# A change to a kernel

A Trainium2 kernel in raw Bass. Each change is traced through the code before it is run; then its result is given, and at the end why.

## The inputs

From the reference program:

~~~python
D_MODEL = 1024
BATCH = 1
SEQ = 512
DEPTH = 1
CHUNK = 64
D_MIX = D_MODEL
D_CONV = D_MIX // 2
CONV_WIDTH = 31
D_GLA_V = D_MIX - D_CONV
GLA_HEADS = 4
GLA_DV = D_GLA_V // GLA_HEADS
GLA_DK = GLA_DV // 2
D_GLA_K = GLA_HEADS * GLA_DK
GATE_RANK = 16
GATE_TAU = 16.0
SPLIT_SIZES = (D_CONV, D_CONV, D_GLA_K, D_GLA_K, D_GLA_V, D_GLA_V, GATE_RANK)
IN_COLS = sum(SPLIT_SIZES)
N_EXPERTS = 16
N_GROUPS = 4
EXPERTS_PER_GROUP = N_EXPERTS // N_GROUPS
TOP_K = 2
D_EXPERT = 704
EPS = 1e-6
kernel_name = 'hybrid_conv_gla_groupmoe_adaln_block'
_drawn_inputs = setup_inputs
def setup_inputs(seed: int = 0) -> dict:
    key = jax.random.key(seed)
    ks = jax.random.split(key, 24)
    f32 = jnp.float32
    nrm = lambda k, shape, s: jax.random.normal(k, shape, f32) * s
    return {
        'x': nrm(ks[0], (BATCH, SEQ, D_MODEL), 1.0),
        'c': nrm(ks[1], (BATCH, D_MODEL), 1.0),
        'w_ada': nrm(ks[2], (DEPTH, D_MODEL, 6 * D_MODEL), 0.3 * D_MODEL ** -0.5),
        'b_ada': nrm(ks[3], (DEPTH, 6 * D_MODEL), 0.05),
        'g_pre_mix': 1.0 + nrm(ks[4], (DEPTH, D_MODEL), 0.05),
        'g_post_mix': 1.0 + nrm(ks[5], (DEPTH, D_MODEL), 0.05),
        'g_pre_ffn': 1.0 + nrm(ks[6], (DEPTH, D_MODEL), 0.05),
        'g_post_ffn': 1.0 + nrm(ks[7], (DEPTH, D_MODEL), 0.05),
        'w_in': nrm(ks[8], (DEPTH, D_MODEL, IN_COLS), D_MODEL ** -0.5),
        'w_dw': nrm(ks[9], (DEPTH, CONV_WIDTH, D_CONV), CONV_WIDTH ** -0.5),
        'b_dw': nrm(ks[10], (DEPTH, D_CONV), 0.02),
        'conv_ln_g': 1.0 + nrm(ks[11], (DEPTH, D_CONV), 0.05),
        'conv_ln_b': nrm(ks[12], (DEPTH, D_CONV), 0.02),
        'w_gate_up': nrm(ks[13], (DEPTH, GATE_RANK, D_GLA_K), GATE_RANK ** -0.5),
        'b_gate': nrm(ks[14], (DEPTH, D_GLA_K), 0.1),
        'gla_norm_g': 1.0 + nrm(ks[15], (DEPTH, GLA_DV), 0.05),
        'w_out': nrm(ks[16], (DEPTH, D_MIX, D_MODEL), D_MIX ** -0.5),
        'w_router': nrm(ks[17], (D_MODEL, N_EXPERTS), D_MODEL ** -0.5),
        'b_router': nrm(ks[18], (N_EXPERTS,), 0.01),
        'w1': nrm(ks[19], (DEPTH, N_EXPERTS, D_MODEL, D_EXPERT), D_MODEL ** -0.5),
        'w3': nrm(ks[20], (DEPTH, N_EXPERTS, D_MODEL, D_EXPERT), D_MODEL ** -0.5),
        'w2': nrm(ks[21], (DEPTH, N_EXPERTS, D_EXPERT, D_MODEL), D_EXPERT ** -0.5),
    }
def setup_inputs(seed=0):
    import zlib
    import numpy as np
    out = dict(_drawn_inputs(seed))
    spreads = {}
    factors = {'g_post_ffn': 6.358,
     'b_dw': 5.876,
     'conv_ln_g': 3.377,
     'conv_ln_b': 4.726,
     'b_gate': 3.09,
     'gla_norm_g': 3.901}
    for name, (base, spread) in spreads.items():
        noise = np.random.default_rng([zlib.crc32(name.encode()), seed]).standard_normal(out[name].shape)
        drawn = base * np.exp(spread * noise) if base else spread * noise
        out[name] = __import__('jax').numpy.asarray(drawn.astype(out[name].dtype))
    for name, factor in factors.items():
        out[name] = (out[name] * factor).astype(out[name].dtype)
    return out
~~~

## The kernel

This version passes the check below. Parts that the changes do not touch are left out, as marked.

~~~python
import concourse.bass as bass
from concourse import mybir
P = 128
BANK = 512
T, D = 512, 1024
NT, KD = T // P, D // P
CONV, WIDTH = 512, 31
NC = CONV // P
HEADS, DK, DV, CHUNK = 4, 64, 128, 64
QK = HEADS * DK
NCH = T // CHUNK
RANK, TAU = 16, 16.0
UNIT = 256
EXPERTS, GROUPS, F = 16, 4, 704
FULL, LAST = F // P, F % P
F2 = F // 2
BLOCK = 128
# ... lines 18 to 20 left out
def build(nc, x, c, w_ada, b_ada, g_pre_mix, g_post_mix, g_pre_ffn, g_post_ffn, w_in, w_dw, b_dw,
# ... lines 22 to 27 left out
    def at(name, shape, dt, offset):
        return nc.alloc_sbuf_tensor_at(name, list(shape), dt, offset=base + 4 * offset).ap()
    PIECE = 2 * F
    RAW, SPLIT = 0, KD * PIECE + 6 * D
# ... lines 32 to 34 left out
    ada_w = at("ada_w", [P, 2, KD, BANK], f32, RAW)
    w_o = at("w_o", [P, KD, D], f32, RAW)
    w_i = at("w_i", [P, 2, KD, UNIT], f32, RAW + 8192)
    o = RAW + 12288
    ada_sum = at("ada_sum", [P, 2, BANK], f32, o)
# ... lines 40 to 45 left out
    h2 = at("h2", [P, NT, D], f32, o)
# ... lines 47 to 50 left out
    dwT = at("dwT", [P, NC, WIDTH], f32, o + 640)
# ... lines 52 to 60 left out
    wo_hi = at("wo_hi", [P, KD, D], f32r, SPLIT)
    wo_lo = at("wo_lo", [P, KD, D], f32r, SPLIT + 8192)
    gate1 = at("gate1", [P, D], f32, SPLIT + 16384)
    o = KEEP
    ident = at("ident", [P, P], f32, o)
    ones = at("ones", [P, P], f32, o + 128)
    later = at("later", [P, P], f32, o + 256)
    w_r = at("w_r", [P, KD, EXPERTS], f32, o + 256)
    before = at("before", [P, P], bf16, o + 384)
# ... lines 70 to 72 left out
    small, o = {}, 0
# ... lines 74 to 77 left out
        small[name] = smalls[:, o:o + n]
# ... lines 79 to 87 left out
    x2 = at("x2", [P, NT, D], f32, o)
    soft_l = at("soft_l", [P, NT, QK], f32, o)
    soft_m = at("soft_m", [P, NT, QK], f32, o + 1024)
    o_sq = at("o_sq", [P, 2, BANK], f32, o + 2048)
    sig = at("sig", [P, 2, BANK], f32, o + 2048)
    o_std = at("o_std", [P, 2, BANK], f32, o + 3072)
    h_tmp = at("h_tmp", [P, 2, BANK], f32, o + 3072)
    o += 4096
# ... lines 96 to 105 stand in the diff
    x_hi = at("x_hi", [P, KD, P], f32r, o + 2048)
    x_lo = at("x_lo", [P, KD, P], f32r, o + 3072)
    o += 5120
    xhat = at("xhat", [P, NT, D], f32, o)
    conv = at("conv", [P, NC, T], f32, o)
    conv_lo = at("conv_lo", [P, NC, T], f32r, o)
    uT = at("uT", [P, NC, WIDTH - 1 + T], f32, o + 2048)
# ... lines 113 to 129 left out
    psum = nc.alloc_psum_tensor("psum", [P, 8 * BANK], f32).ap()
    def bank(b, n=1):
        return psum[:, b * BANK:(b + n) * BANK]
    H1 = psum[:, 0:2 * BANK].rearrange("p (b n) -> p b n", b=2)[:, :, 0:F2]
    H3 = psum[:, 2 * BANK:4 * BANK].rearrange("p (b n) -> p b n", b=2)[:, :, 0:F2]
    TB, YB = 4, 6
# ... lines 136 to 141 left out
    x_v = x[0].rearrange("(t p) d -> p t d", p=P)
    out_v = out[0].rearrange("(t p) d -> p t d", p=P)
    w1_v = w1[0].rearrange("e (k p) f -> e p k f", p=P)
    w3_v = w3[0].rearrange("e (k p) f -> e p k f", p=P)
# ... lines 146 to 152 stand in the diff
    w_out_in, rows_in, w_r_in, lr_in = map(sem, ("w_out_in", "rows_in", "w_r_in", "lr_in"))
# ... lines 154 to 160 stand in the diff
        sem, ("unit_mm", "unit_ok", "z_mm", "gate_parts", "soft_ok", "later_mm"))
    decay_ok, kdec_ok, upd_mm, state_ok, tap_ok = map(sem, ("decay_ok", "kdec_ok", "upd_mm", "state_ok", "tap_ok"))
    mean_mm, cent_ok, csq_ok, var_mm, cstd_ok, cnorm_ok, yconv_ok = map(
        sem, ("mean_mm", "cent_ok", "csq_ok", "var_mm", "cstd_ok", "cnorm_ok", "yconv_ok"))
    o_mm, osq_ok, osum_mm, ostd_ok, ygla_ok = map(sem, ("o_mm", "osq_ok", "osum_mm", "ostd_ok", "ygla_ok"))
    y_mm, yss_ok, ystd_ok, x2_ok, x2ss_ok, x2std_ok, h2_ok = map(
        sem, ("y_mm", "yss_ok", "ystd_ok", "x2_ok", "x2ss_ok", "x2std_ok", "h2_ok"))
    h2T_up, h2T_a, h2T_v, logit_mm, exp_ok, exp_in, mask_ok, rank_mm, pos_ok = map(
        sem, ("h2T_up", "h2T_a", "h2T_v", "logit_mm", "exp_ok", "exp_in", "mask_ok", "rank_mm", "pos_ok"))
    zero_ok, cleared, cleared_more, scattered = map(sem, ("zero_ok", "cleared", "cleared_more", "scattered"))
    eps_ok, xr_ok = map(sem, ("eps_ok", "xr_ok"))
    act_step, pool_step, dve_step = map(sem, ("act_step", "pool_step", "dve_step"))
# ... lines 173 to 182 left out
    def reach(eng, s, value):
        if not isinstance(value, int) or value > 0:
            eng.wait_ge(s, value)
    def chain(eng, s):
        n = [0]
        def link(ins):
            ins.then_inc(s, 1)
            n[0] += 1
            eng.wait_ge(s, n[0])
# ... lines 192 to 197 left out
    UNITS = ([("conv", j, (j * P, CONV + j * P)) for j in range(NC)]
             + [("kv", 0, (2 * CONV + QK,)), ("kv", 1, (V0,)), ("kv", 2, (V0 + UNIT,)), ("q", 0, (2 * CONV,)),
                ("g", 0, (G0,)), ("g", 1, (G0 + UNIT,))])
    NU = len(UNITS)
    LR0 = G0 + HEADS * DV
# ... lines 203 to 208 stand in the diff
                        ("hot0", (NT, EXPERTS)), ("hot1", (NT, EXPERTS)), ("kmax", (2, NT)), ("w", (2, NT)),
                        ("sum", (2, NT)), ("m32", (NT, EXPERTS // 2))):
        n = shape[0] * shape[1]
        part = rt[:, o:o + n].rearrange("p (a b) -> p a b", a=shape[0])
        R[name] = part
# ... lines 214 to 218 left out
    with block:
        @block.sync
        def _(sp):
            row = 0
            for src, n in ((b_ada, 48), (g_pre_mix, 8)):
# ... lines 224 to 231 stand in the diff
                        sp.wait_ge(biased, b - 5)
                    sp.dma_start(ada_bias[0:1, b % 2, :], b_ada[0:1, b * BANK:(b + 1) * BANK]).then_inc(bias_in[b % 2], 16)
            def unit(u):
                starts = UNITS[u][2]
                n = UNIT // len(starts)
                if u >= 2:
                    sp.wait_ge(wi_lo_ok, u - 1)
# ... lines 239 to 261 stand in the diff
                    at_ = raw13[:, 2 * g:2 * g + 2]
                    sp.dma_start(at_[:, :, 0:F], w1_v[e, :, 2 * g:2 * g + 2, :]).then_inc(raw13_in[g], 16)
                    sp.dma_start(at_[:, :, F:], w3_v[e, :, 2 * g:2 * g + 2, :]).then_inc(raw13_in[g], 16)
            def down(i, e):
                for g in range(3):
                    reach(sp, lo2_ok, 6 * (i - 1) + 2 * (g + 1))
                    if g < 2:
                        sp.dma_start(raw2[:, 2 * g:2 * g + 2], w2_v[e, :, 2 * g:2 * g + 2, :]).then_inc(raw2_in[g], 32)
# ... lines 270 to 279 stand in the diff
            def one_pass(i0):
                up(i0 + 1, 1)
                down(i0, 0)
                with sp.Fori(2, EXPERTS) as e:
# ... lines 284 to 298 left out
        def _(gp):
# ... lines 300 to 322 left out
            gp.affine_select(out=small["half"][:, 1:2], in_=small["half"][:, 1:2], compare_op=ALU.is_ge, fill=0.0,
                             base=-CHUNK, pattern=[[0, 1]], channel_multiplier=1).then_inc(consts, 1)
            gp.wait_ge(cols_ok, 1)
            gp.memset(zero, 0.0).then_inc(zero_ok, 1)
            gp.wait_ge(zero_ok, 1)
            def low(u):
                gp.wait_ge(wi_hi_ok, u + 1)
# ... lines 330 to 336 stand in the diff
            low(0)
            gp.wait_ge(lrw_ok, 1)
# ... lines 339 to 348 stand in the diff
            gp.wait_ge(ada_mm, 12)
            gp.memset(k_dec[0:CHUNK, :, 1, :], 0.0).then_inc(pool_step, 1)
# ... lines 351 to 353 left out
            gp.wait_ge(decay_ok, 1)
            gp.tensor_tensor(k_dec[0:CHUNK, :, 0, :], kv[0:CHUNK, :, 0:QK], soft_m[0:CHUNK], ALU.mult).then_inc(kdec_ok, 1)
# ... lines 356 to 365 stand in the diff
                gp.wait_ge(zero_ok, 2)
                with gp.Fori(EXPERTS, ROUNDS * EXPERTS) as b:
# ... lines 368 to 424 left out
        def _(act):
# ... lines 426 to 430 left out
            act.dma_start(dw_rows, w_dw[0]).then_inc(par_in, 16)
# ... lines 432 to 434 left out
            act.dma_start(gate1, g_post_mix.broadcast_to((P, D))).then_inc(rows_in, 16)
            act.dma_start(gate2, g_post_ffn.broadcast_to((P, D))).then_inc(rows_in, 16)
# ... lines 437 to 444 stand in the diff
            act.wait_ge(xr_ok, 1)
            for t in range(NT):
                nc.scalar.activation(xhat[:, t], x_rows[:, t], ACT.Copy, scale=small["xr"][:, t:t + 1]).then_inc(xhat_ok, 1)
            for k in range(KD):
                act.wait_ge(tmp_ok, k + 1)
                nc.scalar.activation(hT_hi[:, k], h_tmp[:, k % 2], ACT.Copy).then_inc(hT_a, 1)
# ... lines 451 to 459 left out
            for u, (what, i, _) in enumerate(UNITS):
# ... lines 461 to 464 left out
                if what == "conv":
                    reach(act, u_ok, i - 1)
                    nc.scalar.activation(sig[:, i % 2], b[:, BANK:], ACT.Sigmoid).then_inc(sig_ok, 1)
                    if i == NC - 1:
# ... lines 469 to 478 stand in the diff
                    nc.scalar.activation(qT.rearrange("p m n -> p (m n)"), b, ACT.Copy, scale=DK ** -0.5).then_inc(unit_ok, 1)
                else:
                    nc.scalar.activation(gT[:, 2 * i:2 * i + 2].rearrange("p m n -> p (m n)"), b, ACT.Silu).then_inc(unit_ok, 1)
                if (what, i) == ("kv", 2):
                    act.wait_ge(z_mm, 1)
                    z = bank(2 * PAIR["z"], 2).rearrange("p (t n) -> p t n", t=NT)
                    link(nc.scalar.activation(soft_l, z, ACT.Abs))
# ... lines 486 to 523 stand in the diff
                act.wait_ge(yss_ok, t + 1)
                nc.scalar.activation(small["ystd"][:, t:t + 1], small["yss"][:, t:t + 1], ACT.Sqrt, scale=1.0 / D,
                                     bias=small["eps"]).then_inc(ystd_ok, 1)
                act.wait_ge(x2_ok, 2 * t + 2)
                nc.scalar.activation(junk, x2[:, t], ACT.Square, accum_out=small["x2ss"][:, t:t + 1]).then_inc(x2ss_ok, 1)
# ... lines 529 to 537 stand in the diff
                g = p // 2
                if p % 2 == 0:
                    act.wait_ge(raw13_in[g], 32 * (i + 1))
                reach(act, fed13, KD * i + p - 3)
                nc.scalar.activation(hi13[:, p % 4], raw13[:, p], ACT.Copy).then_inc(hi13_ok, 1)
# ... lines 543 to 614 left out
            def root(t):
# ... lines 616 to 618 left out
                nc.scalar.activation(small["fstd"][:, t:t + 1], small["fss"][:, t:t + 1], ACT.Sqrt, scale=1.0 / D,
                                     bias=small["eps"]).then_inc(f_std, 1)
# ... lines 621 to 627 left out
        def _(dve):
            v = nc.vector
            link = chain(dve, dve_step)
            v.memset(small["eps"], EPS).then_inc(eps_ok, 1)
            dve.wait_ge(cols_up, 1)
            link(v.tensor_copy(dwT, bank(7)[:, 128:256].rearrange("p (j n) -> p j n", j=NC)[:, :, 0:WIDTH]))
            v.tensor_copy(small["par"][:, 0:77], bank(7)[:, 0:77]).then_inc(cols_ok, 1)
# ... lines 635 to 641 stand in the diff
                    ins = v.scalar_tensor_tensor(out=s, in0=ada_w[:, b % 2, k], scalar=small["csil"][:, k:k + 1],
                                                 in1=s, op0=ALU.mult, op1=ALU.add)
                    if k < KD - 1:
                        link(ins)
                ins.then_inc(ada_summed, 1)
            def ada_row(r):
                dve.wait_ge(ada_mm, 5 + r)
                what, h = r // 2, slice(r % 2 * BANK, (r % 2 + 1) * BANK)
                b = bank(6 + r % 2)
                if r == 0:
                    dve.wait_ge(rows_in, 96)
                if what == 0:
                    v.tensor_tensor(gate1[:, h], b, gate1[:, h], ALU.mult).then_inc(ada_taken, 1)
                elif what == 1:
                    v.tensor_copy(shift2[:, h], b).then_inc(ada_taken, 1)
                elif what == 2:
                    v.scalar_tensor_tensor(out=scale2[:, h], in0=b, scalar=1.0, in1=scale2[:, h], op0=ALU.add,
# ... lines 659 to 669 stand in the diff
            v.scalar_tensor_tensor(out=small["A1"], in0=small["modc"][:, 8:16], scalar=1.0, in1=small["par"][:, 48:56],
                                   op0=ALU.add, op1=ALU.mult).then_inc(mod1_ok, 1)
# ... lines 672 to 675 left out
            for k in range(KD):
                dve.wait_ge(xT_up, k + 1)
                reach(dve, hT_v, k - 1)
                v.tensor_scalar(h_tmp[:, k % 2], bank(k), small["A1"][:, k:k + 1], small["B1"][:, k:k + 1], ALU.mult,
                                ALU.add).then_inc(tmp_ok, 1)
# ... lines 681 to 683 left out
            link(v.memset(uT[:, :, 0:WIDTH - 1], 0.0))
# ... lines 685 to 714 stand in the diff
                dve.wait_ge(upd_mm, n + 1)
                u = bank(6 + n % 2)
                for p in range(2):
                    for h in range(2):
                        rows = slice(h * DK, (h + 1) * DK)
                        src = u[rows, p * QK + h * DV:p * QK + (h + 1) * DV]
                        if n == 0:
                            v.tensor_copy(state[rows, n, p], src).then_inc(state_ok, 1)
                        else:
                            dve.wait_ge(state_ok, 4 * (n - 1) + 2 * p + h + 1)
# ... lines 725 to 735 stand in the diff
            dve.wait_ge(cstd_ok, 1)
            link(v.reciprocal(o_std[:, 0], o_std[:, 0]))
# ... lines 738 to 771 stand in the diff
            dve.wait_ge(exp_ok, 1)
            link(v.tensor_reduce(R["a"], R["p"], AX.X, ALU.add))
            link(v.reciprocal(R["a"], R["a"]))
            link(v.tensor_tensor(R["p"], R["p"], wide(R["a"]), ALU.mult))
            link(v.tensor_tensor(R["sel"], R["p"], small["brow"].unsqueeze(1).broadcast_to(E4), ALU.add))
# ... lines 777 to 849 left out
            def one_pass(i0):
# ... lines 851 to 882 left out
                he_low(i)
# ... lines 884 to 890 stand in the diff
            with dve.If(over > threshold):
                with dve.Fori(1, ROUNDS) as r:
                    one_pass(dve.snap(r * EXPERTS))
            def mix(t):
                dve.wait_ge(f_m1, t + 1)
                v.scalar_tensor_tensor(out=mixed[:, t], in0=back[:, t, 1], scalar=small["wts"][:, NT + t:NT + t + 1],
                                       in1=mixed[:, t], op0=ALU.mult, op1=ALU.add).then_inc(f_mix, 1)
# ... lines 898 to 910 left out
        def _(pe):
            mm = nc.tensor.matmul
# ... lines 913 to 915 left out
            for j in range(NC):
                last = nc.tensor.transpose(bank(7)[:, 128 + 32 * j:128 + 32 * j + WIDTH], dw_rows[:, j * P:(j + 1) * P],
                                           ident[0:WIDTH, 0:WIDTH])
            last.then_inc(cols_up, 1)
            def x_up(k):
                for t in range(NT):
                    if k == 0:
# ... lines 923 to 946 stand in the diff
                    for t in range(NT):
                        for k in range(KD):
# ... lines 949 to 954 stand in the diff
                        for k in range(KD):
                            if u == 0:
                                pe.wait_ge(hT_v, k + 1)
                            mm(bank(b + m), wi_hi[:, s, k, cols], hT_hi[:, k], start=k == 0, stop=False)
                            mm(bank(b + m), wi_hi[:, s, k, cols], hT_lo[:, k], start=False, stop=False)
# ... lines 960 to 973 stand in the diff
            for t in range(NT):
                for k in range(KD):
                    for n, (h, w) in enumerate(((hT_hi, lr_hi), (hT_hi, lr_lo), (hT_lo, lr_hi))):
                        last = mm(b[:, t * RANK:(t + 1) * RANK], h[:, k, t * P:(t + 1) * P], w[:, k],
# ... lines 978 to 994 stand in the diff
                last = mm(bank(2 * PAIR["z"], 2)[:, t * QK:(t + 1) * QK], lrT[:, t * P:(t + 1) * P], w_up, start=True, stop=True)
# ... lines 996 to 1020 stand in the diff
                for p in range(2):
                    last = mm(bank(6 + n % 2)[:, p * QK:(p + 1) * QK], k_dec[:, n // 2, n % 2, p * P:(p + 1) * P],
# ... lines 1023 to 1032 stand in the diff
                    pe.wait_ge(state_ok, 4 * n + 4)
# ... lines 1034 to 1072 stand in the diff
                mm(dst, before, R["mask"][:, t], start=True, stop=t == 0)
                for s in range(t):
                    mm(dst, ones_b, R["mask"][:, s], start=False, stop=s == t - 1)
            for s in range(NT):
                last = mm(bank(1)[:, NT * EXPERTS:(NT + 1) * EXPERTS], ones_b, R["mask"][:, s], start=s == 0, stop=s == NT - 1)
            last.then_inc(rank_mm, 1)
            def turn_x(i):
                pe.wait_ge(xe_in, 16 * (i + 1))
                reach(pe, helo_ok, i - 1)
                for k in range(KD):
                    last = nc.tensor.transpose(bank(TB, 2)[:, k * P:(k + 1) * P], xe[:, k * P:(k + 1) * P], ident)
                last.then_inc(xeT_up, 1)
            def first(i):
                pe.wait_ge(xhl_ok, 2 * i + 2)
                reach(pe, he_ok, i)
                for p in range(KD):
                    pe.wait_ge(lo13_ok, KD * i + p + 1)
                    for n, (s, w) in enumerate(((x_hi, hi13), (x_hi, lo13), (x_lo, hi13))):
                        for b in range(4):
                            last = mm(bank(b)[:, 0:F2], s[:, p], w[:, p % 4, b * F2:(b + 1) * F2],
# ... lines 1093 to 1152 left out
~~~

## The check

Each version is built for the chip and then run in the instruction-level simulator with its race detector on. The run must end, and the outputs must be finite and agree with the reference within bounds. A version can fail by a data race, a semaphore race, a deadlock, NaN or inf, wrong values, a read of memory that it has not written, or a refusal by the build. The simulator fills memory that was never written with NaN and refuses most reads of bytes that still belong to an earlier tile.

## Change 1, to the kernel above

~~~diff
--- before.py
+++ after.py
@@ -96,10 +96,10 @@
     x_rows = at("x_rows", [P, NT, D], f32, o)
     kv = at("kv", [P, NT, 3 * QK], f32, o)
     g_hi = at("g_hi", [P, HEADS, T], f32r, o)
-    y_tmp = at("y_tmp", [P, D], f32, o + 2048)
     gT = at("gT", [P, HEADS, T], f32, o + 3072)
     g_lo = at("g_lo", [P, HEADS, T], f32r, o + 3072)
-    h2T = at("h2T", [P, KD, T], f32, o)
+    h2T = at("h2T", [P, NT, KD, P], f32, o)
+    y_tmp = at("y_tmp", [P, D], f32, o + 4096)
     zero_more = at("zero_more", [P, 256], f32, o + 4096)
     xe = at("xe", [P, D], f32, o)
     xeT = at("xeT", [P, KD, P], f32, o + 1024)
@@ -146,7 +146,8 @@
     w2_v = w2[0, :, 0:FULL * P, :].rearrange("e (k p) d -> e p k d", p=P)
     def sem(name):
         return nc.alloc_semaphore(name)
-    x_in, par_in, consts, cols_up, cols_ok = map(sem, ("x_in", "par_in", "consts", "cols_up", "cols_ok"))
+    par_in, consts, cols_up, cols_ok = map(sem, ("par_in", "consts", "cols_up", "cols_ok"))
+    x_in = [sem(f"x_in{t}") for t in range(NT)]
     ada_in = [sem(f"ada_in{i}") for i in range(2)]
     bias_in = [sem(f"bias_in{i}") for i in range(2)]
     ada_summed, ada_mm, ada_taken = map(sem, ("ada_summed", "ada_mm", "ada_taken"))
@@ -154,7 +155,8 @@
     wi_in = [sem(f"wi_in{i}") for i in range(2)]
     wi_hi_ok, wi_lo_ok, wo_hi_ok, wo_lo_ok, lrw_ok, biased = map(
         sem, ("wi_hi_ok", "wi_lo_ok", "wo_hi_ok", "wo_lo_ok", "lrw_ok", "biased"))
-    yhi_ok, ylo_ok, tmp_ok, lr_mm, lrT_mm, x_ag = map(sem, ("yhi_ok", "ylo_ok", "tmp_ok", "lr_mm", "lrT_mm", "x_ag"))
+    yhi_ok, ylo_ok, tmp_ok, lr_mm, lrT_mm = map(sem, ("yhi_ok", "ylo_ok", "tmp_ok", "lr_mm", "lrT_mm"))
+    x_again = [sem(f"x_again{i}") for i in range(2)]
     xhat_ok, xT_up, mod1_ok, hT_a, hT_v = map(sem, ("xhat_ok", "xT_up", "mod1_ok", "hT_a", "hT_v"))
     conv_mm, sig_ok, u_ok = map(sem, ("conv_mm", "sig_ok", "u_ok"))
     unit_mm, unit_ok, z_mm, gate_parts, soft_ok, later_mm = map(
@@ -203,6 +205,7 @@
     PAIR = {("conv", 0): 0, ("conv", 1): 1, ("conv", 2): 2, ("conv", 3): 0, "lr": 1, ("kv", 0): 2, ("kv", 1): 0,
             ("kv", 2): 1, "z": 2, ("q", 0): 0, ("g", 0): 1, "later": 2, ("g", 1): 0}
     O_BANK = [4, 5, 0, 1]
+    GLA_FIRST = [*range(NC, KD), *range(NC)]
     R = {}
     o = 0
     for name, shape in (("sh", (NT, EXPERTS)), ("p", (NT, EXPERTS)), ("sel", (NT, EXPERTS)), ("q", (4, NT * GROUPS)),
@@ -224,8 +227,10 @@
                 sp.dma_start(par_rows[row:row + n, :], src.rearrange("o (r q) -> (o r) q", q=P)).then_inc(par_in, 16)
                 row += n
             def ada(b):
-                if b >= 2:
-                    sp.wait_ge(ada_summed, b - 1)
+                if 2 <= b < 6:
+                    sp.wait_ge(ada_mm, b - 1)
+                elif b >= 6:
+                    sp.wait_ge(ada_summed, b - 5)
                 sp.dma_start(ada_w[:, b % 2], w_ada_v[:, :, b * BANK:(b + 1) * BANK]).then_inc(ada_in[b % 2], 16)
                 if b >= 4:
                     if b >= 6:
@@ -239,23 +244,28 @@
                 for m, c0 in enumerate(starts):
                     sp.dma_start(w_i[:, u % 2, :, m * n:(m + 1) * n], w_in_v[:, :, c0:c0 + n]).then_inc(
                         wi_in[u % 2], 32 // len(starts))
-            ada(0)
-            ada(1)
-            sp.dma_start(x_rows, x_v).then_inc(x_in, 16)
-            ada(2)
-            ada(3)
+            for t in range(NT):
+                sp.dma_start(x_rows[:, t], x_v[:, t]).then_inc(x_in[t], 16)
+            for b in range(4):
+                ada(b)
             unit(0)
             sp.dma_start(w_lr, w_in_v[:, :, LR0:LR0 + RANK]).then_inc(lr_in, 16)
             unit(1)
-            for i in range(8):
-                ada(4 + i)
-                unit(2 + i)
-            sp.wait_ge(zero_ok, 1)
+            ada(4)
+            ada(5)
+            for u, blocks in ((2, (6,)), (3, (7,)), (4, (8, 9)), (5, (10,)), (6, (11,))):
+                unit(u)
+                for b in blocks:
+                    ada(b)
             for q in range(4):
+                if q < 3:
+                    unit(7 + q)
+                else:
+                    sp.wait_ge(ada_summed, 8)
+                    sp.dma_start(w_o, w_out[0].rearrange("(k p) n -> p k n", p=P)).then_inc(w_out_in, 16)
+                sp.wait_ge(zero_ok, 1)
                 sp.dma_start(table[0:EXPERTS, :, q * 256:(q + 1) * 256].rearrange("b p d -> p b d"),
                              zero.unsqueeze(1).broadcast_to((P, EXPERTS, 256))).then_inc(cleared, 16)
-            sp.wait_ge(ada_summed, 12)
-            sp.dma_start(w_o, w_out[0].rearrange("(k p) n -> p k n", p=P)).then_inc(w_out_in, 16)
             def up(i, e):
                 for g in range(4):
                     reach(sp, lo13_ok, KD * (i - 1) + 2 * (g + 1))
@@ -270,10 +280,13 @@
                     else:
                         sp.dma_start(raw2[:, 4], w2_v[e, :, 4, :]).then_inc(raw2_in[g], 16)
                         sp.dma_start(raw2[0:LAST, 5], w2[0, e, FULL * P:, :]).then_inc(raw2_in[g], 16)
+            sp.wait_ge(kdec_ok, 2)
+            sp.dma_start(x2[:, 0:2], x_v[:, 0:2]).then_inc(x_again[0], 16)
             sp.wait_ge(wo_lo_ok, KD)
             up(0, 0)
             sp.wait_ge(ygla_ok, HEADS)
-            sp.dma_start(x2, x_v).then_inc(x_ag, 16)
+            sp.wait_ge(cnorm_ok, NC)
+            sp.dma_start(x2[:, 2:4], x_v[:, 2:4]).then_inc(x_again[1], 16)
             sp.wait_ge(scattered, 32 * NT)
             sp.wait_ge(cleared, 64)
             sp.wait_ge(tap_ok, NC * WIDTH)
@@ -330,7 +343,7 @@
                 gp.tensor_tensor(wi_lo[:, u % 2], w_i[:, u % 2], wi_hi[:, u % 2].bitcast(f32), ALU.subtract).then_inc(wi_lo_ok, 1)
                 gp.wait_ge(wi_lo_ok, u + 1)
             def bias(r):
-                gp.wait_ge(ada_summed, 5 + r)
+                gp.wait_ge(ada_summed, 1 + r)
                 gp.wait_ge(bias_in[r % 2], 16 * (r // 2 + 1))
                 gp.tensor_tensor(ada_sum[0:1, r % 2], ada_sum[0:1, r % 2], ada_bias[0:1, r % 2], ALU.add).then_inc(biased, 1)
                 gp.wait_ge(biased, r + 1)
@@ -339,10 +352,11 @@
             gp.tensor_tensor(lr_lo, w_lr, lr_hi.bitcast(f32), ALU.subtract).then_inc(lrw_ok, 1)
             gp.wait_ge(lrw_ok, 2)
             low(1)
-            for r in range(8):
-                low(2 + r)
-                bias(r)
-                if r == 6:
+            for u in range(2, NU):
+                low(u)
+                for r in {2: (0, 1), 3: (2,), 4: (3, 4), 5: (5,), 6: (6, 7)}.get(u, ()):
+                    bias(r)
+                if u == 8:
                     gp.wait_ge(gate_parts, 1)
                     gp.tensor_tensor(soft_l, soft_l, soft_m, ALU.add).then_inc(soft_ok, 1)
                     gp.wait_ge(soft_ok, 1)
@@ -356,10 +370,10 @@
             gp.wait_ge(kdec_ok, 1)
             gp.tensor_tensor(k_dec[CHUNK:P, :, 1, :], kv[CHUNK:P, :, 0:QK], soft_m[CHUNK:P], ALU.mult).then_inc(kdec_ok, 1)
             gp.wait_ge(kdec_ok, 2)
-            for k in range(KD):
-                gp.wait_ge(wo_hi_ok, k + 1)
+            for n, k in enumerate(GLA_FIRST):
+                gp.wait_ge(wo_hi_ok, n + 1)
                 gp.tensor_tensor(wo_lo[:, k], w_o[:, k], wo_hi[:, k].bitcast(f32), ALU.subtract).then_inc(wo_lo_ok, 1)
-                gp.wait_ge(wo_lo_ok, k + 1)
+                gp.wait_ge(wo_lo_ok, n + 1)
             over = most(gp)
             with gp.If(over > threshold):
                 gp.memset(zero_more, 0.0).then_inc(zero_ok, 1)
@@ -437,8 +451,8 @@
             act.dma_start(scale2, g_pre_ffn.broadcast_to((P, D))).then_inc(rows_in, 16)
             act.wait_ge(cols_ok, 1)
             link(nc.scalar.activation(small["csil"], small["par"][:, 56:64], ACT.Silu))
-            act.wait_ge(x_in, 16)
-            for t in range(NT):
+            for t in range(NT):
+                act.wait_ge(x_in[t], 16)
                 link(nc.scalar.activation(xhat[:, t], x_rows[:, t], ACT.Square, accum_out=small["xss"][:, t:t + 1]))
             act.wait_ge(eps_ok, 1)
             link(nc.scalar.activation(small["xstd"], small["xss"], ACT.Sqrt, scale=1.0 / D, bias=small["eps"]))
@@ -469,10 +483,11 @@
                         act.wait_ge(lr_mm, 1)
                         nc.scalar.activation(lr_rows, bank(2 * PAIR["lr"])[:, 0:NT * RANK].rearrange("p (t n) -> p t n", t=NT),
                                              ACT.Copy).then_inc(unit_ok, 1)
+                elif what == "kv":
+                    if i == 0:
                         act.wait_ge(lrT_mm, 1)
                         act.wait_ge(consts, 10)
                         nc.scalar.activation(lrT[0:RANK, :], bank(2 * PAIR["lr"] + 1)[0:RANK, :], ACT.Copy).then_inc(unit_ok, 1)
-                elif what == "kv":
                     nc.scalar.activation(kv[:, :, i * QK:(i + 1) * QK], b.rearrange("p (t n) -> p t n", t=NT), ACT.Copy).then_inc(unit_ok, 1)
                 elif what == "q":
                     act.wait_ge(lr_mm, 1)
@@ -486,38 +501,39 @@
                     link(nc.scalar.activation(soft_l, soft_l, ACT.Exp, scale=-1.0))
                     link(nc.scalar.activation(soft_l, soft_l, ACT.Ln, bias=1.0))
                     nc.scalar.activation(soft_m, z, ACT.Relu, scale=-1.0).then_inc(gate_parts, 1)
-                if (what, i) == ("g", 0):
+                if (what, i) == ("q", 0):
                     act.wait_ge(later_mm, 1)
                     link(nc.scalar.activation(soft_m, bank(2 * PAIR["later"], 2).rearrange("p (t n) -> p t n", t=NT), ACT.Exp, scale=-1.0 / TAU))
                     nc.scalar.activation(small["decay"], bank(6)[:, 0:16], ACT.Exp, scale=-1.0 / TAU).then_inc(decay_ok, 1)
                     act.dma_start(w_r, w_router.rearrange("(k p) e -> p k e", p=P)).then_inc(w_r_in, 16)
             act.wait_ge(w_out_in, 16)
-            for k in range(KD):
+            for k in GLA_FIRST:
                 nc.scalar.activation(wo_hi[:, k], w_o[:, k], ACT.Copy).then_inc(wo_hi_ok, 1)
+            for h in range(HEADS):
+                act.wait_ge(o_mm, h + 1)
+                reach(act, osum_mm, h - 1)
+                nc.scalar.activation(o_sq[:, h % 2], bank(O_BANK[h]), ACT.Square).then_inc(osq_ok, 1)
+            for h in range(HEADS):
+                act.wait_ge(osum_mm, h + 1)
+                reach(act, ygla_ok, h - 1)
+                nc.scalar.activation(o_std[:, h % 2], bank(6 + h % 2), ACT.Sqrt, scale=1.0 / DV, bias=small["eps"]).then_inc(ostd_ok, 1)
+            for h in range(HEADS):
+                act.wait_ge(ygla_ok, h + 1)
+                nc.scalar.activation(g_hi[:, h], gT[:, h], ACT.Copy).then_inc(yhi_ok, 1)
             for j in range(NC):
                 act.wait_ge(cent_ok, j + 1)
                 reach(act, var_mm, j - 1)
                 nc.scalar.activation(o_sq[:, j % 2], conv[:, j], ACT.Square).then_inc(csq_ok, 1)
             act.wait_ge(var_mm, NC)
             nc.scalar.activation(o_std[:, 0], bank(3), ACT.Sqrt, scale=1.0 / CONV, bias=small["eps"]).then_inc(cstd_ok, 1)
-            for h in range(HEADS):
-                act.wait_ge(o_mm, h + 1)
-                reach(act, osum_mm, h - 1)
-                nc.scalar.activation(o_sq[:, h % 2], bank(O_BANK[h]), ACT.Square).then_inc(osq_ok, 1)
-            for h in range(HEADS):
-                act.wait_ge(osum_mm, h + 1)
-                if h == 0:
-                    act.wait_ge(cnorm_ok, NC)
-                reach(act, ygla_ok, h - 1)
-                nc.scalar.activation(o_std[:, h % 2], bank(6 + h % 2), ACT.Sqrt, scale=1.0 / DV, bias=small["eps"]).then_inc(ostd_ok, 1)
             for j in range(NC):
                 act.wait_ge(cnorm_ok, j + 1)
                 link(nc.scalar.activation(conv[:, j], conv[:, j], ACT.Silu, scale=small["par"][:, 68 + j:69 + j],
                                           bias=small["par"][:, 72 + j:73 + j]))
                 nc.scalar.activation(conv_hi[:, j], conv[:, j], ACT.Copy).then_inc(yhi_ok, 1)
-            for h in range(HEADS):
-                act.wait_ge(ygla_ok, h + 1)
-                nc.scalar.activation(g_hi[:, h], gT[:, h], ACT.Copy).then_inc(yhi_ok, 1)
+            def h2T_out(t):
+                act.wait_ge(h2T_up, t + 1)
+                nc.scalar.activation(h2T[:, t, 0:4].rearrange("p k n -> p (k n)"), bank(2 * t), ACT.Copy).then_inc(h2T_a, 1)
             for t in range(NT):
                 act.wait_ge(y_mm, t + 1)
                 nc.scalar.activation(junk, bank(2 * t, 2), ACT.Square, accum_out=small["yss"][:, t:t + 1]).then_inc(yss_ok, 1)
@@ -529,9 +545,9 @@
                 act.wait_ge(x2ss_ok, t + 1)
                 nc.scalar.activation(small["x2std"][:, t:t + 1], small["x2ss"][:, t:t + 1], ACT.Sqrt, scale=1.0 / D,
                                      bias=small["eps"]).then_inc(x2std_ok, 1)
-            for k in range(0, KD, 2):
-                act.wait_ge(h2T_up, k + 1)
-                nc.scalar.activation(h2T[:, k], bank(k), ACT.Copy).then_inc(h2T_a, 1)
+                if t >= 1:
+                    h2T_out(t - 1)
+            h2T_out(NT - 1)
             act.wait_ge(exp_in, 1)
             nc.scalar.activation(R["p"], R["sh"], ACT.Exp).then_inc(exp_ok, 1)
             def split13(i, p):
@@ -635,7 +651,7 @@
             dve.wait_ge(act_step, 1)
             def ada(b):
                 dve.wait_ge(ada_in[b % 2], 16 * (b // 2 + 1))
-                reach(dve, ada_mm, b - 1)
+                reach(dve, ada_mm, b - 1 if b >= 6 else 0)
                 s = ada_sum[:, b % 2]
                 link(v.tensor_scalar(s, ada_w[:, b % 2, 0], small["csil"][:, 0:1], None, ALU.mult))
                 for k in range(1, KD):
@@ -659,11 +675,8 @@
                                            op1=ALU.mult).then_inc(ada_taken, 1)
                 else:
                     v.tensor_tensor(gate2[:, h], b, gate2[:, h], ALU.mult).then_inc(ada_taken, 1)
-            ada(0)
             dve.wait_ge(act_step, 1 + NT + 1)
             v.reciprocal(small["xr"], small["xstd"]).then_inc(xr_ok, 1)
-            for b in range(1, 4):
-                ada(b)
             dve.wait_ge(ada_mm, 4)
             link(v.tensor_tensor(small["modc"], bank(7)[:, 0:16], small["par"][:, 0:16], ALU.add))
             link(v.tensor_copy(small["B1"], small["modc"][:, 0:8]))
@@ -685,30 +698,37 @@
             def gated(j):
                 dve.wait_ge(sig_ok, j + 1)
                 v.tensor_tensor(uT[:, j, WIDTH - 1:], bank(2 * PAIR["conv", j]), sig[:, j % 2], ALU.mult).then_inc(u_ok, 1)
-            def taps(j):
-                dve.wait_ge(u_ok, j + 1)
-                v.tensor_scalar(conv[:, j], uT[:, j, 0:T], dwT[:, j, 0:1], small["par"][:, 64 + j:65 + j], ALU.mult,
-                                ALU.add).then_inc(tap_ok, 1)
-                with dve.Fori(1, WIDTH) as tap:
+            def taps(j, first, last):
+                if first == 0:
+                    dve.wait_ge(u_ok, j + 1)
+                    v.tensor_scalar(conv[:, j], uT[:, j, 0:T], dwT[:, j, 0:1], small["par"][:, 64 + j:65 + j], ALU.mult,
+                                    ALU.add).then_inc(tap_ok, 1)
+                    first = 1
+                with dve.Fori(first, last) as tap:
                     dve.wait_ge(tap_ok, tap + WIDTH * j)
                     v.scalar_tensor_tensor(out=conv[:, j], in0=uT[:, j, bass.ds(tap, T)], scalar=dwT[:, j, bass.ds(tap, 1)],
                                            in1=conv[:, j], op0=ALU.mult, op1=ALU.add).then_inc(tap_ok, 1)
+            ada(4)
             gated(0)
-            ada(4)
+            ada(5)
+            ada(6)
             gated(1)
-            ada(5)
+            ada_row(0)
+            ada(7)
+            ada_row(1)
+            ada(8)
             gated(2)
-            ada_row(0)
-            ada(6)
+            ada_row(2)
+            ada(9)
+            ada_row(3)
             gated(3)
-            ada_row(1)
-            ada(7)
-            for j in range(NC):
-                taps(j)
-                for r in (2 + j, 3 + j) if j == 0 else (3 + j,):
-                    ada_row(r)
-                    ada(6 + r) if r < 6 else None
-            ada_row(7)
+            ada(10)
+            ada_row(4)
+            ada(11)
+            for r in range(5, 8):
+                ada_row(r)
+            for j in range(NC - 1):
+                taps(j, 0, WIDTH)
             dve.wait_ge(decay_ok, 1)
             n_state = 0
             for n in range(NCH):
@@ -725,11 +745,23 @@
                             v.scalar_tensor_tensor(out=state[rows, n, p], in0=state[rows, n - 1, p],
                                                    scalar=small["decay"][rows, p * NCH + n:p * NCH + n + 1], in1=src,
                                                    op0=ALU.mult, op1=ALU.add).then_inc(state_ok, 1)
-            def y_low(k):
-                dve.wait_ge(yhi_ok, k + 1)
+            def y_low(n):
+                k = GLA_FIRST[n]
+                dve.wait_ge(yhi_ok, n + 1)
                 src, hi, lo = (conv, conv_hi, conv_lo) if k < NC else (gT, g_hi, g_lo)
                 v.tensor_tensor(lo[:, k % NC], src[:, k % NC], hi[:, k % NC].bitcast(f32), ALU.subtract).then_inc(ylo_ok, 1)
-            dve.wait_ge(mean_mm, 1)
+            taps(NC - 1, 0, WIDTH // 2)
+            dve.wait_ge(unit_ok, 8)
+            for h in range(HEADS):
+                dve.wait_ge(ostd_ok, h + 1)
+                link(v.reciprocal(o_std[:, h % 2], o_std[:, h % 2]))
+                link(v.tensor_tensor(o_std[:, h % 2], bank(O_BANK[h]), o_std[:, h % 2], ALU.mult))
+                v.scalar_tensor_tensor(out=gT[:, h], in0=o_std[:, h % 2], scalar=small["par"][:, 76:77], in1=gT[:, h],
+                                       op0=ALU.mult, op1=ALU.mult).then_inc(ygla_ok, 1)
+            for n in range(HEADS):
+                y_low(n)
+            taps(NC - 1, WIDTH // 2, WIDTH)
+            dve.wait_ge(mean_mm, NC)
             for j in range(NC):
                 v.scalar_tensor_tensor(out=conv[:, j], in0=bank(2), scalar=-1.0 / CONV, in1=conv[:, j], op0=ALU.mult,
                                        op1=ALU.add).then_inc(cent_ok, 1)
@@ -738,34 +770,30 @@
             dve.wait_ge(cent_ok, NC)
             for j in range(NC):
                 v.tensor_tensor(conv[:, j], conv[:, j], o_std[:, 0], ALU.mult).then_inc(cnorm_ok, 1)
-            dve.wait_ge(unit_ok, 8)
-            for h in range(HEADS):
-                dve.wait_ge(ostd_ok, h + 1)
-                link(v.reciprocal(o_std[:, h % 2], o_std[:, h % 2]))
-                link(v.tensor_tensor(o_std[:, h % 2], bank(O_BANK[h]), o_std[:, h % 2], ALU.mult))
-                v.scalar_tensor_tensor(out=gT[:, h], in0=o_std[:, h % 2], scalar=small["par"][:, 76:77], in1=gT[:, h],
-                                       op0=ALU.mult, op1=ALU.mult).then_inc(ygla_ok, 1)
-            for k in range(2 * NC):
-                y_low(k)
+            for n in range(HEADS, KD):
+                y_low(n)
+            def h2T_out(t):
+                dve.wait_ge(h2T_up, t + 1)
+                v.tensor_copy(h2T[:, t, 4:KD].rearrange("p k n -> p (k n)"), bank(2 * t + 1)).then_inc(h2T_v, 1)
             for t in range(NT):
                 dve.wait_ge(ystd_ok, t + 1)
                 link(v.reciprocal(small["yr"][:, t:t + 1], small["ystd"][:, t:t + 1]))
                 v.scalar_tensor_tensor(out=y_tmp, in0=bank(2 * t, 2), scalar=small["yr"][:, t:t + 1], in1=gate1,
                                        op0=ALU.mult, op1=ALU.mult).then_inc(x2_ok, 1)
                 dve.wait_ge(x2_ok, 2 * t + 1)
-                dve.wait_ge(x_ag, 16)
+                dve.wait_ge(x_again[t // 2], 16)
                 v.tensor_tensor(x2[:, t], x2[:, t], y_tmp, ALU.add).then_inc(x2_ok, 1)
+                if t >= 1:
+                    h2T_out(t - 1)
                 dve.wait_ge(x2std_ok, t + 1)
                 link(v.reciprocal(small["x2r"][:, t:t + 1], small["x2std"][:, t:t + 1]))
                 link(v.scalar_tensor_tensor(out=h2[:, t], in0=x2[:, t], scalar=small["x2r"][:, t:t + 1], in1=scale2,
                                             op0=ALU.mult, op1=ALU.mult))
                 v.tensor_tensor(h2[:, t], h2[:, t], shift2, ALU.add).then_inc(h2_ok, 1)
-            for k in range(1, KD, 2):
-                dve.wait_ge(h2T_up, k + 1)
-                v.tensor_copy(h2T[:, k], bank(k)).then_inc(h2T_v, 1)
-            dve.wait_ge(logit_mm, 1)
+            h2T_out(NT - 1)
+            dve.wait_ge(logit_mm, NT)
             E4 = (P, NT, EXPERTS)
-            lg = bank(0)[:, 0:NT * EXPERTS].rearrange("p (t e) -> p t e", t=NT)
+            lg = psum.rearrange("p (t e) -> p t e", t=NT)[:, :, 0:EXPERTS]
             wide = lambda a: a.unsqueeze(2).broadcast_to(E4)
             link(v.tensor_reduce(R["a"], lg, AX.X, ALU.max))
             v.tensor_tensor(R["sh"], lg, wide(R["a"]), ALU.subtract).then_inc(exp_in, 1)
@@ -884,7 +912,6 @@
                 for p in range(3, 6):
                     split2(i, p)
                 y_out(i)
-            dve.wait_ge(scattered, 32 * NT)
             link(v.memset(he[:, F:], 0.0))
             one_pass(0)
             over = most(dve)
@@ -923,24 +950,31 @@
                         pe.wait_ge(xhat_ok, t + 1)
                     last = nc.tensor.transpose(bank(k)[:, t * P:(t + 1) * P], xhat[:, t, k * P:(k + 1) * P], ident)
                 last.then_inc(xT_up, 1)
+            pe.wait_ge(cols_ok, 1)
+            pe.wait_ge(act_step, 1)
+            def ada_cols(b):
+                pe.wait_ge(ada_in[b % 2], 16 * (b // 2 + 1))
+                for j in range(4):
+                    for k in range(KD):
+                        last = mm(bank(7)[:, 4 * b + j:4 * b + j + 1], ada_w[:, b % 2, k, j * P:(j + 1) * P],
+                                  small["csil"][:, k:k + 1], start=k == 0, stop=k == KD - 1)
+                last.then_inc(ada_mm, 1)
+            ada_cols(0)
+            ada_cols(1)
             for k in range(KD - 1):
                 x_up(k)
-            pe.wait_ge(cols_ok, 1)
-            for b in range(4):
-                pe.wait_ge(ada_summed, b + 1)
-                for j in range(4):
-                    last = mm(bank(7)[:, 4 * b + j:4 * b + j + 1], ada_sum[:, b % 2, j * P:(j + 1) * P], ones[:, 0:1],
-                              start=True, stop=True)
-                last.then_inc(ada_mm, 1)
+            ada_cols(2)
+            ada_cols(3)
             pe.wait_ge(mod1_ok, 1)
             x_up(KD - 1)
             def ada_row(r):
                 pe.wait_ge(biased, r + 1)
                 reach(pe, ada_taken, r - 1)
                 mm(bank(6 + r % 2), ones, ada_sum[:, r % 2], start=True, stop=True).then_inc(ada_mm, 1)
-            def product(u):
+            def product(u, rows=()):
                 what, i, _ = UNITS[u]
                 b, s = 2 * PAIR[what, i], u % 2
+                rows = list(rows)
                 pe.wait_ge(wi_hi_ok, u + 1)
                 if what == "kv":
                     pe.wait_ge(wi_lo_ok, u + 1)
@@ -949,6 +983,8 @@
                             for n, (h, w) in enumerate(((hT_hi, wi_hi), (hT_hi, wi_lo), (hT_lo, wi_hi))):
                                 last = mm(bank(b, 2)[:, t * QK:(t + 1) * QK], h[:, k, t * P:(t + 1) * P], w[:, s, k],
                                           start=k == 0 and n == 0, stop=k == KD - 1 and n == 2)
+                        if t == 1 and rows:
+                            ada_row(rows.pop(0))
                 else:
                     for m in range(2):
                         cols = slice(m * P, (m + 1) * P)
@@ -960,14 +996,17 @@
                         pe.wait_ge(wi_lo_ok, u + 1)
                         for k in range(KD):
                             last = mm(bank(b + m), wi_lo[:, s, k, cols], hT_hi[:, k], start=False, stop=k == KD - 1)
+                        if m == 0 and rows:
+                            ada_row(rows.pop(0))
                 last.then_inc(unit_mm, 1)
+                for r in rows:
+                    ada_row(r)
             product(0)
             product(1)
-            product(2)
             ada_row(0)
+            product(2, (1, 2))
             pe.wait_ge(u_ok, 1)
-            product(3)
-            ada_row(1)
+            product(3, (3, 4))
             pe.wait_ge(u_ok, 2)
             pe.wait_ge(lrw_ok, 2)
             b = bank(2 * PAIR["lr"])
@@ -978,17 +1017,16 @@
                                   start=k == 0 and n == 0, stop=k == KD - 1 and n == 2)
             last.then_inc(lr_mm, 1)
             pe.wait_ge(u_ok, 3)
-            product(4)
+            product(4, (5,))
             pe.wait_ge(unit_ok, 1)
             for t in range(NT):
                 last = mm(bank(2 * PAIR["lr"] + 1)[0:RANK, t * P:(t + 1) * P], lr_rows[:, t], ident, start=True, stop=True)
             last.then_inc(lrT_mm, 1)
-            ada_row(2)
             pe.wait_ge(u_ok, 4)
-            product(5)
+            ada_row(6)
+            product(5, (7,))
             pe.wait_ge(unit_ok, 2)
             product(6)
-            ada_row(3)
             pe.wait_ge(rows_in, 96)
             pe.wait_ge(unit_ok, 3)
             for t in range(NT):
@@ -996,25 +1034,20 @@
             last.then_inc(z_mm, 1)
             pe.wait_ge(unit_ok, 4)
             product(7)
-            ada_row(4)
-            pe.wait_ge(unit_ok, 5)
-            product(8)
-            ada_row(5)
             pe.wait_ge(soft_ok, 1)
             for t in range(NT):
                 last = mm(bank(2 * PAIR["later"], 2)[:, t * QK:(t + 1) * QK], later, soft_l[:, t], start=True, stop=True)
-            reach(pe, ada_taken, 5)
+            pe.wait_ge(ada_taken, 8)
             for t in range(NT):
                 for p in range(2):
                     last = mm(bank(6)[:, p * NCH + 2 * t:p * NCH + 2 * t + 2], soft_l[:, t, p * P:(p + 1) * P], small["half"],
                               start=True, stop=True)
             last.then_inc(later_mm, 1)
+            pe.wait_ge(unit_ok, 5)
+            product(8)
             pe.wait_ge(unit_ok, 6)
             product(9)
             pe.wait_ge(decay_ok, 1)
-            ada_row(6)
-            ada_row(7)
-            pe.wait_ge(ada_taken, 8)
             pe.wait_ge(kdec_ok, 2)
             for n in range(NCH):
                 reach(pe, state_ok, 4 * (n - 1))
@@ -1023,10 +1056,6 @@
                               kv[:, n // 2, QK + p * QK:QK + (p + 1) * QK], start=True, stop=True)
                 last.then_inc(upd_mm, 1)
             pe.wait_ge(unit_ok, 8)
-            pe.wait_ge(tap_ok, NC * WIDTH)
-            for j in range(NC):
-                last = mm(bank(2), ones, conv[:, j], start=j == 0, stop=j == NC - 1)
-            last.then_inc(mean_mm, 1)
             for h in range(HEADS):
                 rows = slice(h % 2 * DK, (h % 2 + 1) * DK)
                 for n in range(NCH):
@@ -1034,39 +1063,58 @@
                     last = mm(bank(O_BANK[h])[:, n * CHUNK:(n + 1) * CHUNK], state[rows, n, h // 2],
                               qT[rows, h // 2, n * CHUNK:(n + 1) * CHUNK], start=True, stop=True)
                 last.then_inc(o_mm, 1)
-            for j in range(NC):
-                pe.wait_ge(csq_ok, j + 1)
-                mm(bank(3), ones, o_sq[:, j % 2], start=j == 0, stop=j == NC - 1).then_inc(var_mm, 1)
             for h in range(HEADS):
                 pe.wait_ge(osq_ok, h + 1)
                 reach(pe, ostd_ok, h - 1)
                 mm(bank(6 + h % 2), ones, o_sq[:, h % 2], start=True, stop=True).then_inc(osum_mm, 1)
-            pe.wait_ge(cstd_ok, 1)
-            pe.wait_ge(wo_lo_ok, KD)
-            for t in range(NT):
-                for k in range(KD):
+            def conv_mean(j):
+                pe.wait_ge(tap_ok, (j + 1) * WIDTH)
+                mm(bank(2), ones, conv[:, j], start=j == 0, stop=j == NC - 1).then_inc(mean_mm, 1)
+            def y_part(t, part):
+                for n, k in enumerate(GLA_FIRST):
+                    if n // NC != part:
+                        continue
                     if t == 0:
-                        pe.wait_ge(ylo_ok, k + 1)
+                        pe.wait_ge(ylo_ok, n + 1)
+                        pe.wait_ge(wo_lo_ok, n + 1)
                     hi, lo = (conv_hi, conv_lo) if k < NC else (g_hi, g_lo)
-                    for n, (y, w) in enumerate(((hi, wo_hi), (hi, wo_lo), (lo, wo_hi))):
+                    for m, (y, w) in enumerate(((hi, wo_hi), (hi, wo_lo), (lo, wo_hi))):
                         for h in range(2):
                             last = mm(bank(2 * t + h), y[:, k % NC, t * P:(t + 1) * P], w[:, k, h * BANK:(h + 1) * BANK],
-                                      start=k == 0 and n == 0, stop=k == KD - 1 and n == 2)
-                last.then_inc(y_mm, 1)
-            for k in range(KD):
-                for t in range(NT):
-                    if k == 0:
-                        pe.wait_ge(h2_ok, t + 1)
-                    last = nc.tensor.transpose(bank(k)[:, t * P:(t + 1) * P], h2[:, t, k * P:(k + 1) * P], ident)
+                                      start=n == 0 and m == 0, stop=n == KD - 1 and m == 2)
+                return last
+            for j in range(NC - 1):
+                conv_mean(j)
+            pe.wait_ge(ostd_ok, HEADS)
+            y_part(0, 0)
+            y_part(2, 0)
+            conv_mean(NC - 1)
+            y_part(3, 0)
+            for j in range(NC):
+                pe.wait_ge(csq_ok, j + 1)
+                mm(bank(3), ones, o_sq[:, j % 2], start=j == 0, stop=j == NC - 1).then_inc(var_mm, 1)
+            y_part(0, 1).then_inc(y_mm, 1)
+            pe.wait_ge(cstd_ok, 1)
+            y_part(1, 0)
+            for t in range(1, NT):
+                y_part(t, 1).then_inc(y_mm, 1)
+            def turn_h2(t):
+                pe.wait_ge(h2_ok, t + 1)
+                for k in range(KD):
+                    last = nc.tensor.transpose(bank(2 * t, 2)[:, k * P:(k + 1) * P], h2[:, t, k * P:(k + 1) * P], ident)
                 last.then_inc(h2T_up, 1)
+            def logits(t):
+                pe.wait_ge(h2T_a, t + 1)
+                pe.wait_ge(h2T_v, t + 1)
+                for k in range(KD):
+                    last = mm(bank(2 * t)[:, 0:EXPERTS], h2T[:, t, k], w_r[:, k], start=k == 0, stop=k == KD - 1)
+                last.then_inc(logit_mm, 1)
             pe.wait_ge(w_r_in, 16)
-            pe.wait_ge(h2T_a, KD // 2)
-            pe.wait_ge(h2T_v, KD // 2)
-            for t in range(NT):
-                for k in range(KD):
-                    last = mm(bank(0)[:, t * EXPERTS:(t + 1) * EXPERTS], h2T[:, k, t * P:(t + 1) * P], w_r[:, k],
-                              start=k == 0, stop=k == KD - 1)
-            last.then_inc(logit_mm, 1)
+            turn_h2(0)
+            for t in range(1, NT):
+                turn_h2(t)
+                logits(t - 1)
+            logits(NT - 1)
             pe.wait_ge(mask_ok, 1)
             for t in range(NT):
                 dst = bank(1)[:, t * EXPERTS:(t + 1) * EXPERTS]
~~~

### Trace

1. The diff, in order.
- `h2T` becomes `[P, NT, KD, P]` at o. `y_tmp` moves to o + 4096.
- `x_in` becomes four semaphores and `x_ag` becomes two `x_again`. `GLA_FIRST` is new.
- SP: x loads first, the ada, unit, clear and w_o order changes, and x2 reloads in two halves.
- Pool: bias thresholds and interleaving, and `wo_lo` order.
- Act: lrT moves to kv 0, decay to q 0, GLA goes before conv, and h2T is copied per token tile.
- DVE: blocks 0 to 3 of ada leave, taps split, GLA goes first, logits come from four banks, and the `scattered` wait goes.
- PE: `ada_cols`, rows inside products, later before product 8, split y, and per-tile h2 turns and logits.

2. Can `ada_cols` read or clobber wrongly? PE waits `cols_ok` 1, `act_step` 1 and `ada_in`. Those cover DVE's bank 7 reads (the dwT copy is linked), csil and the weights. Block b uses columns 4b to 4b+3 of bank 7, each a closed group of eight k. The Trainium skill's PSUM page says the first matmul clears bits and not data, so finished columns survive. `[P,128]` by `[P,1]` gives `[128,1]`, the same product as the old sum over partitions. `ada_mm` reaches 4 before DVE reads `modc`.

3. ada slots. SP's `ada(2..5)` wait `ada_mm` 1..4, the PE read of block b-2. `ada(6)` waits `ada_summed` 1, which is block 4, and `ada(11)` waits 6, block 9. DVE `ada(6)` waits `ada_mm` 5, row 0 in the same ada_sum slot, and `ada(11)` waits 10, row 5. Blocks 4 and 5 meet an unused ada_sum. Bias r waits `ada_summed` 1+r. The total is 8, which is what the w_o load waits.

4. Does row interleaving form a cycle? Row 0 needs `biased` 1, hence `low(2)` and block 4; product 0 precedes it. The split of unit u+2 on Act is partly left out. Row 1, inside product 2, needs block 5, and DVE reaches that after `gated(0)`. Row 2 needs `low(3)` and block 6. Row 3, inside product 3, needs `low(4)`, fed by `unit_mm` 3, and block 7, which waits `ada_mm` 6, row 1. Row 5, inside product 4, needs `low(5)` (`unit_mm` 4, raised before row 4) and block 9, which waits row 3; its `ada_taken` 4 is DVE row 3. Row 6 needs block 10, which waits row 4. Row 7 needs block 11, which waits row 5, and `ada_taken` 6. SP feeds unit 4 before blocks 8 and 9; block 9 waits `biased` 4, which needs `low(4)`. Every edge points backward.

5. Unit banks and `unit_ok`. The count is lr 1, lrT 2, kv0 3, kv1 4, kv2 5, q 6, g0 7, g1 8. Product 6 on banks 2 and 3 waits 2. z on 4 and 5 waits 3, product 7 on 0 and 1 waits 4. Later on 4 and 5 waits `soft_ok`, after Act's z reads. Product 8 waits 5 and product 9 waits 6. Bank 6 waits `ada_taken` 8. Act at q 0 waits `later_mm`, which PE issues after product 7 and before product 8. `soft_ok` needs `low(8)` and `gate_parts`; SP has issued unit 8 once `low(6)` is done. This order closes.

6. x2 halves. Floats 0 to 2047 are soft_l and soft_m. `kdec_ok` 2 follows `decay_ok`, which follows `later_mm`, so the PE, Act and Pool reads are finished. Floats 2048 to 4095 are o_sq and o_std, covered by `ygla_ok` 4 and `cnorm_ok` 4; the latter follows `cstd_ok` and `var_mm` 4. DVE waits `x_again[t // 2]`.

7. w_r overwrites `later` exactly (128 floats at o + 256). Its DMA follows `later_mm`. The k_dec memset waits `ada_mm` 12, equal to 4 + 8. Its exact aliases are left out.

8. Taps. `taps(3, 0, 15)` gives 1 + 14 = 15 increments. The resumed trip, tap 15, waits 15 + 93 = 108, exactly reached, and tap 30 waits 123. PE's `conv_mean(3)` waits 124, and DVE waits `mean_mm` 4.

9. GLA and y banks. DVE's reads of banks 4, 5, 0 and 1 are linked, and `y_low` follows them; the first y matmul waits `ylo_ok` 1. Banks 6 and 7 wait `ostd_ok` 4. Banks 2 and 3 hold mean and var; y tile 1 starts after `cstd_ok`, which follows every cent read. Could `y_part(0, 1)` ahead of that wait hang? It needs `ylo_ok` 8, fed by cstd, whose var matmuls are already issued. Start is only at n=0, m=0 and stop at n=7, m=2. Both h targets are separate banks, so no group clears another.

10. Order indices. `GLA_FIRST` is 4..7, 0..3. Act splits w_o in that order, Pool waits n+1, Act raises `yhi_ok` for four g tiles and then four conv tiles, and `y_low` maps n to k the same way. Act's csq writes o_sq only after all four `osum_mm`. cstd writes o_std[0] after Act has seen `ygla_ok` 4.

11. h2T and y_tmp. h2T fills o to o + 4095 and y_tmp fills o + 4096 to o + 5119, inside the 5120 region. Does h2T[0] overwrite g_hi while y still reads it? Its copy needs `h2T_up` 1, and PE issues that turn after all y; PE matmuls complete in program order by the skill's TensorE page. `zero_more` is written only after the routing that follows the logits.

12. Per-tile turns. Turn t uses banks 2t and 2t+1 after `h2_ok`, past every y read. Act copies bank 2t and DVE bank 2t+1, so they do not collide. logits(t) overwrites bank 2t after both copies. For t=1, DVE's `h2T_out(0)` needs only `h2_ok` 1, and Act's needs the same turn, so neither blocks x2std. Splitting 4096 floats by t gives strides of 1024, bank 2t, columns 0 to 15. DVE waits `logit_mm` 4.

13. Removed `dve.wait_ge(scattered, 32 * NT)` before the memset of `he[:, F:]`. Does he share bytes with the scatter's source? The addresses of he and raw2 and the scatter are left out. RAW to SPLIT spans 11264 + 6144 floats, the sizes of raw13 and six w2 rows; h2's offset falls around that second part, and SP keeps its `scattered` and `cleared` waits before the w2 loads. That makes h2 overlap weights live beside he, so he sharing h2 is unlikely. An alias with another scatter operand cannot be settled from the printed lines.

14. The printed counters close at their first, middle and last trips, and no cycle or bank conflict appears. The riskiest access is the he memset, for which the layout gives only indirect support. Next is h2T[0] over g_hi, closed by `pe.wait_ge(h2_ok, t + 1)` coming after all y matmuls, with `act.wait_ge(h2T_up, t + 1)`. A pass is forecast; a data race over left-out aliases is the main alternative.

Verdict before the run: it passes the check (chance of passing: 77 in 100).

### Result

The version failed with a data race.

~~~text
RaceCondition: Single-core race (core 0)
WRITE(y_tmp_101) without proper synchronization with prior op READ(g_lo_99) which is PE instruction #1087, but this WRITE is only synchronized with PE instructions through #1069.
Prior Instruction I-4228 :  PE Matmult out=[dt.float32@psum_set+1536:[[4096, 128], [1, 512]]] in=[dt.float32r@wo_hi_75_set+6656:[[8192, 128], [1, 512]], dt.float32r@g_lo_99_set+1152:[[2048, 128], [1, 128]]] start_tensor_calc=False stop_tensor_calc=False tile_size=(128, 128) tile_position=(0, 0) 
Current Instruction I-2261 : DVE TensorScalarPtr wait:S[dve_step]>=70 out=[dt.float32@y_tmp_101_set:[[1024, 128], [1, 1024]]] in=[dt.float32@psum_set:[[4096, 128], [1, 1024]], dt.float32@smalls_84_set+143:[[264, 128], [1, 1]], dt.float32@gate1_77_set:[[1024, 128], [1, 1024]]] op0=AluOpType.mult reverse0=False op1=AluOpType.mult reverse1=False apply_transpose=False is_tensor_scalar_addr=False is_scalar_tensor_tensor=True is_tensor_tensor_scan=False negate_second_output=False  update:S[x2_ok]++1
~~~

## Trying a fix

The message has the DVE write of `y_tmp` (PSUM +0, so t = 0) covered through PE #1069, while PE #1087 still reads `g_lo`+1152. That is head 2, token tile 1; `wo_hi`+6656 is k = 6, half 1, and PSUM +1536 is bank 3: `y_part(1, 0)`. `g_lo` spans o+3072 to o+5119, so moving `y_tmp` to o+4096 put it on heads 2 and 3. PE raises `y_mm` 1 after `y_part(0, 1)`, before `y_part(1, 0)`; through `yss_ok` and `ystd_ok` that lets DVE write. All g reads must precede `y_mm` 1. Tiles 2 and 3 already do. Moving tile 1's g part behind `cstd_ok` but before `y_part(0, 1)` needs no further wait; returning `y_tmp` to o+2048 would collide with `h2T[2]`.

~~~diff
--- before.py
+++ after.py
@@ -1094,7 +1094,7 @@
                 pe.wait_ge(csq_ok, j + 1)
                 mm(bank(3), ones, o_sq[:, j % 2], start=j == 0, stop=j == NC - 1).then_inc(var_mm, 1)
-            y_part(0, 1).then_inc(y_mm, 1)
             pe.wait_ge(cstd_ok, 1)
             y_part(1, 0)
+            y_part(0, 1).then_inc(y_mm, 1)
             for t in range(1, NT):
                 y_part(t, 1).then_inc(y_mm, 1)
~~~

Every `g_lo` read now precedes the matmul that raises `y_mm` 1, so DVE's first `y_tmp` write follows them all. The earlier `cstd_ok` wait needs only the four var matmuls already issued, and `y_part(0, 1)` depends on cstd through `ylo_ok` anyway, so no cycle appears. Banks 2 and 3 stay guarded and counts are unchanged. The main remaining risk is a second race hidden behind this one, such as the `he` memset without its `scattered` wait. Chance of passing: 79 in 100.

The patched version passed the check.

The pass confirms the order: all reads of `g_lo` now come before `y_mm` 1, which `y_tmp`'s first write follows. This cures the fault (the patched version was not run on a chip). It gives up issuing tile 1's GLA matmuls after `y_mm` 1, beside tile 0's norm. The cause's "All g reads must precede `y_mm` 1" is too strong: a DVE wait for `y_mm` 2 before that write would also do. The try's "would collide with `h2T[2]`" holds. At t = 3 Act writes its half of `h2T[2]` after waiting for `x2_ok` 8, but DVE copies the other half after the last add that reads `y_tmp` in its own program order alone, with no wait for `x2_ok` 8. The printed lines therefore rule out `o + 2048` with this `h2T`, unless a DVE wait, directly or through other waits, or a drain orders that copy after the add.

## Why change 1 failed

The deciding rule, from the message, is that a write needs ordering after earlier reads of its bytes by another engine. Before the change the layout met it: `y_tmp` sat at `o + 2048`, between `g_hi` and `g_lo`. The Trainium skill's overview calls unsynchronised access by independent engines a real hazard, so a chip could form tile 1 with overwritten low parts (not run).

The trace in hindsight. Step 11 went wrong. It placed `y_tmp` at "o + 4096 to o + 5119, inside the 5120 region" and, of the y operands, asked only about `g_hi`, against `h2T`. It never set the moved `y_tmp` against `g_lo`. Step 9 looked at `y_part(0, 1)` ahead of `y_part(1, 0)`, but only for a hang. Step 11's "PE issues that turn after all y" protects `h2T` only.

Step 13 put `h2` near the second part of RAW, but only `o = RAW + 12288` is printed and the lines between it and `h2` are left out, so that inference had only weak support. Its suspicion about the removed `scattered` wait did not materialise: the patched version also lacks that wait and passes. Step 14 therefore ranked the wrong access as riskiest.

To carry over. When a buffer moves inside a hand-placed region, or the order of the instructions around it changes, compute its byte range against every alias. For each overlap, check that each write is ordered, directly or through other waits, after every earlier read or write of those bytes, by another engine, a DMA or the same engine.
